# A change to a kernel

A Trainium2 kernel in Tile. Each change is traced through the code before it is run; then its result is given, and at the end why.

## The inputs

From the reference program:

~~~python
D_MODEL = 1024
BATCH = 1
SEQ = 256
DEPTH = 1
N_META = 16
DN_HEADS = 4
DN_HEAD_DIM = 128
DN_WIDTH = DN_HEADS * DN_HEAD_DIM
DN_CONV = 4
DN_CHUNK = 64
SB_HEADS = 8
SB_HEAD_DIM = 64
SB_WIDTH = SB_HEADS * SB_HEAD_DIM
SB_BLOCK = 128
N_BRANCH = 2
IN_COLS = 4 * DN_WIDTH + 2 * DN_HEADS + 3 * SB_WIDTH + N_BRANCH * D_MODEL
SPLIT_POINTS = [3 * DN_WIDTH, 4 * DN_WIDTH, 4 * DN_WIDTH + DN_HEADS, 4 * DN_WIDTH + 2 * DN_HEADS,
                4 * DN_WIDTH + 2 * DN_HEADS + 3 * SB_WIDTH]
COL_DN_V0 = 2 * DN_WIDTH
COL_SB_V0 = 4 * DN_WIDTH + 2 * DN_HEADS + 2 * SB_WIDTH
N_GROUPS = 4
EXPERTS_PER_GROUP = 8
TOP_K_IN_GROUP = 2
EXPERT_FF = 256
DEEPNORM_ALPHA = (2.0 * DEPTH) ** 0.25
DEEPNORM_BETA = (8.0 * DEPTH) ** -0.25
LN_EPS = 1e-5
RMS_EPS = 1e-6
kernel_name = "hybrid_gdn_stickbreak_hiermoe_block"
~~~

The reference program's inputs, by name, type and shape:

~~~text
x: float32 [1, 256, 1024]
meta_tokens: float32 [16, 1024]
ln_emb_g: float32 [1024]
ln_emb_b: float32 [1024]
w_in: float32 [1, 1024, 5640]
b_gate: float32 [1, 2, 1024]
dn_conv_w: float32 [1, 4, 1536]
dn_a_log: float32 [1, 4]
dn_dt_bias: float32 [1, 4]
dn_norm_g: float32 [1, 128]
w_branch_dn: float32 [1, 512, 1024]
w_branch_sb: float32 [1, 512, 1024]
w_out: float32 [1, 1024, 1024]
ln1_g: float32 [1, 1024]
ln1_b: float32 [1, 1024]
router_group_w: float32 [1, 1024, 4]
router_group_b: float32 [1, 4]
router_expert_w: float32 [1, 4, 1024, 8]
router_expert_b: float32 [1, 4, 8]
expert_w_gate: float32 [1, 4, 8, 1024, 256]
expert_w_up: float32 [1, 4, 8, 1024, 256]
expert_w_down: float32 [1, 4, 8, 256, 1024]
ln2_g: float32 [1, 1024]
ln2_b: float32 [1, 1024]
~~~

## The kernel

This version passes the check below. Parts that the changes do not touch are left out, as marked.

~~~python
from contextlib import ExitStack
import concourse.bass as bass
import concourse.tile as tile
from concourse import mybir
from concourse._compat import with_exitstack
F32 = mybir.dt.float32
F32R = mybir.dt.float32r
BF16 = mybir.dt.bfloat16
I32 = mybir.dt.int32
U32 = mybir.dt.uint32
AF = mybir.ActivationFunctionType
ALU = mybir.AluOpType
AX = mybir.AxisListType
PSUM = bass.MemoryType.PSUM
P = 128
D = 1024
KT = 8
NM = 16
NT = 256
L = NM + NT
HD = 4
HS = 8
NG = 4
EG = 8
NE = NG * EG
FF = 256
CAP = 64
NSLOT = 2 * NT
EXU = 11
EXL = 2
EXD = 2
NB = 4
ND = 2
POOLQ = (5, 7, 9, 11, 13, 15)
WB = 3
WR = 3
DVE_SUB = (6, 8, 10)
OVJ = 13
NW1 = 10
NW2 = 12
LN_EPS = 1e-5
RMS_EPS = 1e-6
ALPHA = 2.0 ** 0.25
NEG = -1.0e30
def f32(ap):
    return ap.bitcast(F32)
def bc(ap, shape):
    return ap.broadcast_to(shape)
def weave(fill, *chains):
    done = [0.0] * len(chains)
    live = [True] * len(chains)
    for _ in fill:
        for i, (g, n) in enumerate(chains):
            done[i] += n
            while live[i] and done[i] >= 1.0:
                done[i] -= 1.0
                live[i] = next(g, "end") != "end"
def drain(g):
    for _ in g:
        pass
@with_exitstack
def block_kernel(ctx: ExitStack, tc: tile.TileContext, io, out, dbg=None):
    nc = tc.nc
    V, A, G, T, S = nc.vector, nc.scalar, nc.gpsimd, nc.tensor, nc.sync
    ctx.enter_context(tc.manual_schedule(engines={mybir.EngineType.Pool}))
    A.preload_act_table_set("silu_and_others")
    const = ctx.enter_context(tc.tile_pool(name="const", bufs=1))
    psp_cm = tc.tile_pool(name="psp", bufs=1, space=PSUM)
    psp = psp_cm.__enter__()
    PB = {"acc": 2, "gd": 3, "sb": 3}
    def ps(tag, name):
        return psp.tile([P, 512], F32, tag=tag, bufs=PB[tag], name=name)
    def v4(t):
        return t.rearrange("p (h t) -> p h t", h=HD)
    late_cm = tc.tile_pool(name="late", bufs=1)
    lt = late_cm.__enter__()
    br_cm = tc.tile_pool(name="br", bufs=1)
    br = br_cm.__enter__()
    ht_cm = tc.tile_pool(name="ht", bufs=1)
    ht = ht_cm.__enter__()
    x0_cm = tc.tile_pool(name="x0", bufs=1)
    x0 = x0_cm.__enter__()
    xt = [x0.tile([P, D], F32, name=f"x{i}") for i in range(2)]
    xm = x0.tile([NM, D], F32, name="xm")
    rows = x0.tile([96, P], F32, name="rows")
# ... lines 86 to 93 left out
    NROW = 81
    wba = ht.tile([P, KT, 8], F32, name="wba")
    alog = ht.tile([P, HD], F32, name="alog")
    dtb = ht.tile([P, HD], F32, name="dtb")
    ident = const.tile([P, P], F32, name="ident")
    G.memset(ident, 0.0)
    G.affine_select(ident, ident, pattern=[[-1, P]], compare_op=ALU.not_equal, fill=1.0, base=0, channel_multiplier=1)
    one1 = const.tile([P, 1], F32, name="one1")
    V.memset(one1, 1.0)
    half = ht.tile([P, HD], F32, name="half")
    V.memset(half, 0.5)
    mhalf = const.tile([P, HD], F32, name="mhalf")
    V.memset(mhalf, -0.5)
    le = ht.tile([P, P], F32, name="le")
    G.memset(le, 1.0)
    G.affine_select(le, le, pattern=[[1, P]], compare_op=ALU.is_ge, fill=0.0, base=0, channel_multiplier=-1)
    gt = ht.tile([P, P], F32, name="gt")
    G.memset(gt, 1.0)
    G.affine_select(gt, gt, pattern=[[-1, P]], compare_op=ALU.is_gt, fill=0.0, base=0, channel_multiplier=1)
    ones = ht.tile([P, P], F32, name="ones")
    G.memset(ones, 1.0)
    def same(t, b, n):
        t = t.rearrange("p (r j) -> p r j", j=b)
        G.affine_select(t, t, pattern=[[-b, n // b], [0, b]], compare_op=ALU.is_ge, fill=0.0, base=0, channel_multiplier=1)
        G.affine_select(t, t, pattern=[[b, n // b], [0, b]], compare_op=ALU.is_ge, fill=0.0, base=b - 1, channel_multiplier=-1)
    lem = ht.tile([64, 64], F32, name="lem")
    G.tensor_copy(lem, le[:64, :64])
    same(lem, 16, 64)
    gtm = ht.tile([64, 64], F32, name="gtm")
    G.tensor_copy(gtm, gt[:64, :64])
    same(gtm, 16, 64)
    def norm_stats(xa, n, name):
        st = const.tile([P, 2, 6], F32, name=f"st_{name}", tag="st", bufs=3)
        for i in range(2):
            V.bn_stats(st[:n, i, :], xa[:n, i * 512:(i + 1) * 512])
        return row_stats(st, n, name)
    def row_stats(st, n, name):
        mv = const.tile([P, 2], F32, name=f"mv_{name}", tag="mv", bufs=8)
        V.bn_aggr(mv[:n], st[:n])
        r = const.tile([P, 1], F32, name=f"rs_{name}", tag="rs", bufs=8)
        G.tensor_scalar(r[:n], mv[:n, 1:2], LN_EPS, None, op0=ALU.add)
        G.tensor_tensor(r[:n], r[:n], mhalf[:n, :1], op=ALU.pow)
        return mv, r
    warm = x0.tile([P, 512], F32, name="warm")
# ... lines 138 to 148 left out
    cols = const.tile([P, NROW], F32, name="cols")
# ... lines 150 to 155 left out
    hTh = ht.tile([P, KT, L], F32R, name="hTh")
    hTl = ht.tile([P, KT, L], F32R, name="hTl")
    for k in range(KT):
# ... lines 159 to 161 left out
        hf = x0.tile([P, L], F32, name=f"hf{k}", tag="hf", bufs=3)
# ... lines 163 to 170 left out
    gs_cm = tc.tile_pool(name="gs", bufs=1, reuse_waits="tile")
    mx = gs_cm.__enter__()
    def load_split(src, name, pool=None, bufs=WB, sub=None):
        a, b = src.shape[1:]
        raw, wh, wl = (
            pl_.tile([P, 1024], dt, name=f"{n}_{name}", tag=n, bufs=bf).rearrange("p (a b) -> p a b", a=a)
            for n, dt, pl_, bf in (("wr", F32, lt, WR), ("wh", F32R, pool or lt, bufs), ("wl", F32R, pool or lt, bufs)))
        S.dma_start(raw, src)
        A.copy(wh, raw)
        (sub or V).tensor_sub(wl, raw, f32(wh))
        return wh, wl
    def mm3(pt, lh, ll, rh, rl, first, last):
        T.matmul(pt, lh, rh, start=first, stop=False)
        T.matmul(pt, lh, rl, start=False, stop=False)
        T.matmul(pt, ll, rh, start=False, stop=last)
    w_in = io["w_in"].rearrange("(k p) c -> p k c", p=P)
    todo, split = [], []
    def columns(c0, n, n0, use):
        todo.extend((c0 + j * P, n0, use, j) for j in range(n // P))
# ... lines 190 to 204 left out
    hsel = ht.tile([64, HD], F32, name="hsel")
    lt_ = ht.tile([P, P], F32, name="lt_")
    ltm = ht.tile([64, 64], F32, name="ltm")
    idb = const.tile([P, P], BF16, name="idb")
    ltb = const.tile([P, P], BF16, name="ltb")
    negu = ht.tile([P, P], BF16, name="negu")
    negm = ht.tile([P, P], BF16, name="negm")
    off = {b: ht.tile([P, P], F32, name=f"off{b}") for b in (4, 8, 16, 32, 64, 128)}
    n2 = ht.tile([P, P], F32, name="n2")
    def masks():
        G.memset(hsel, 1.0)
        G.affine_select(hsel, hsel, pattern=[[-16, HD]], compare_op=ALU.is_ge, fill=0.0, base=0, channel_multiplier=1)
        G.affine_select(hsel, hsel, pattern=[[16, HD]], compare_op=ALU.is_ge, fill=0.0, base=15, channel_multiplier=-1)
# ... lines 218 to 223 left out
        G.tensor_scalar(negu, gt, NEG, None, op0=ALU.mult)
# ... lines 225 to 235 left out
        G.affine_select(n2, n2, pattern=[[-1, P]], compare_op=ALU.not_equal, fill=1.0, base=0, channel_multiplier=1)
        yield
    qkv = mx.tile([P, 12, L], F32, name="qkv")
# ... lines 239 to 241 left out
    def conv_use(r):
        def use(pt, j):
            y = qkv[:, r + j, :]
            A.activation(y, pt[:, :L], AF.Identity, scale=ccol(3, r + j))
            for s in (1, 2, 3):
                V.scalar_tensor_tensor(y[:, s:], pt[:, :L - s], ccol(3 - s, r + j), y[:, s:], op0=ALU.mult, op1=ALU.add)
            A.activation(y, y, AF.Silu)
        return use
    zT = mx.tile([P, 4, NT], F32, name="zT")
    def z_use(pt, j):
        A.activation(zT[:, j, :], pt[:, NM:L], AF.Sigmoid)
        V.scalar_tensor_tensor(zT[:, j, :], pt[:, NM:L], ngcol, zT[:, j, :], op0=ALU.mult, op1=ALU.mult)
    odT = [br.tile([P, HD, NT], F32R, name=f"od{n}") for n in "hl"]
    sqT = mx.tile([P, 4, NT], F32, name="sqT")
    skT = mx.tile([P, 4, L], F32, name="skT")
    sv = [mx.tile([P, 512], F32, name=f"sv{i}") for i in range(2)]
    svm = [mx.tile([64, 512], F32, name=f"svm{i}") for i in range(2)]
    for t in svm:
        V.memset(t, 0.0)
    osT = [br.tile([P, 4, NT], F32R, name=f"os{n}") for n in "hl"]
    N0, N1 = NM + P, NM + 2 * P
    wms = [mx.tile([P, 64], F32, name=f"wm{i}") for i in range(2)]
    for w in wms:
        V.memset(w, 0.0)
    def sq_use(pt, j):
        A.copy(sqT[:, j, :], pt[:, NM:L])
    def sk_use(pt, j):
        A.copy(skT[:, j, :], pt[:, :L])
    def sv_use(pt, j):
        t = mx.tile([P, L], F32, name=f"svT{j}", tag="svT", bufs=2)
        A.copy(t, pt[:, :L])
        pt2 = ps("sb", f"psv{j}")
        for i, (n, c0) in enumerate(((P, NM), (P, NM + P), (NM, 0))):
            T.transpose(pt2[:n, i * P:(i + 1) * P], t[:, c0:c0 + n], ident)
        cs = slice(j * P, (j + 1) * P)
        for i in range(2):
            A.copy(sv[i][:, cs], pt2[:, i * P:(i + 1) * P])
            A.copy(svm[i][32 * i:32 * i + NM, cs], pt2[:NM, 2 * P:3 * P])
    gate = br.tile([P, 16, NT], F32, name="gate")
    def gate_use(pt, j):
        A.activation(gate[:, j, :], pt[:, NM:L], AF.Sigmoid, bias=bgcol(j))
# ... lines 283 to 295 left out
    wbh = mx.tile([P, KT, 8], F32R, name="wbh")
    wbl = mx.tile([P, KT, 8], F32R, name="wbl")
# ... lines 298 to 302 left out
    baT = mx.tile([8, 64 + NT], F32, name="baT")
# ... lines 304 to 309 left out
    bb = mx.tile([P, 9], F32, name="bb")
    aa = mx.tile([P, 9], F32, name="aa")
# ... lines 312 to 316 left out
    jm = mx.tile([64, 2, HD], F32, name="jm")
# ... lines 318 to 322 left out
    gg = mx.tile([P, 9], F32, name="gg")
    beta = mx.tile([P, 9], F32, name="beta")
    dec = mx.tile([P, 3, 8], F32, name="dec")
    decm = mx.tile([64, 1], F32, name="decm")
    nedec = mx.tile([P, 8], F32, name="nedec")
# ... lines 328 to 330 left out
    def gating():
        xin = mx.tile([P, 3, 9], F32, name="xin")
# ... lines 333 to 336 left out
        je = mx.tile([64, HD], F32, name="je")
# ... lines 338 to 343 left out
        zz = mx.tile([P, 9], F32, name="zz")
# ... lines 345 to 347 left out
        z2 = mx.tile([P, 9], F32, name="z2")
        V.tensor_mul(z2, zz, zz)
        poly = mx.tile([P, 9], F32, name="poly")
# ... lines 351 to 353 left out
        V.scalar_tensor_tensor(poly, poly, 1.0, zz, op0=ALU.add, op1=ALU.mult)
        V.tensor_scalar_mul(poly, poly, 2.0)
        V.scalar_tensor_tensor(poly, aa, 0.0, poly, op0=ALU.max, op1=ALU.add)
# ... lines 357 to 365 left out
    def invert(n, nh, mtf, name, box):
        bufs = 1 if n == 64 else 2
        def pst(nm):
            return ps("gd", f"{nm}{name}")[:n, :nh * n].rearrange("p (h t) -> p h t", h=nh)
        def level(b):
            mb = mx.tile([n, nh, n], F32R, name=f"mb{b}{name}", tag=f"mb{n}", bufs=2 * bufs)
            G.tensor_tensor(mb, mtf, bc(off[b][:n, None, :n], [n, nh, n]), op=ALU.mult)
            return mb
        pT = mx.tile([n, nh, n], F32R, name=f"pT{name}", tag=f"pT{n}", bufs=bufs)
        pN = mx.tile([n, nh, n], F32R, name=f"pN{name}", tag=f"pN{n}", bufs=bufs)
# ... lines 376 to 383 left out
        while b <= top:
# ... lines 385 to 388 left out
            xo = mx.tile([n, nh, n], F32R, name=f"xo{b}{name}", tag=f"xo{n}", bufs=bufs)
# ... lines 390 to 404 left out
        xo = mx.tile([n, nh, n], F32R, name=f"xo{name}", tag=f"xo{n}", bufs=bufs)
# ... lines 406 to 409 left out
        tT = mx.tile([n, nh, n], F32, name=f"tT{name}", tag=f"mb{n}", bufs=2 * bufs)
# ... lines 411 to 414 left out
    def junk():
        return mx.tile([P, P], F32, name="junk", tag="junk", bufs=2)
    def meta(box):
        kTm = mx.tile([P, 64], F32, name="kTm")
        vTm = mx.tile([P, 64], F32, name="vTm")
# ... lines 420 to 422 left out
        ssm = mx.tile([64, 1], F32, name="ssm")
        A.activation(junk()[:64], pk[:64, :P], AF.Square, accum_out=ssm)
        vsm = mx.tile([64, 1], F32, name="vsm")
        V.tensor_scalar_add(ssm, ssm, RMS_EPS)
        G.tensor_tensor(vsm, ssm, half[:64, :1], op=ALU.pow)
        sm = mx.tile([64, 1], F32, name="sm")
        V.reciprocal(sm, ssm)
        V.tensor_mul(sm, sm, beta[:64, 8:9])
        vscm = mx.tile([64, P], F32, name="vscm")
        coefm = mx.tile([64, 1], F32, name="coefm")
        V.tensor_mul(coefm, sm, decm)
        coef4 = mx.tile([64, HD], F32, name="coef4")
        V.tensor_scalar(coef4, hsel, coefm, None, op0=ALU.mult)
        kdm = mx.tile([64, HD, P], F32, name="kdm")
# ... lines 437 to 439 left out
        am = mx.tile([64, 64], F32, name="am")
# ... lines 441 to 444 left out
        em = mx.tile([64, 64], F32, name="em")
        A.activation(em, pd[:64, :64], AF.Exp)
        V.tensor_mul(em, em, ltm)
        mtfm = mx.tile([64, 1, 64], F32, name="mtfm")
# ... lines 449 to 460 left out
        vpm = mx.tile([64, P], F32, name="vpm")
# ... lines 462 to 465 left out
        St = mx.tile([P, HD, P], F32, name="St0", tag="St", bufs=2)
# ... lines 467 to 469 left out
    def local(c, box):
        tok = slice(NM + c * P, NM + (c + 1) * P)
        Aall = mx.tile([P, HD, P], F32, name=f"Aall{c}", tag="gtmp", bufs=2)
# ... lines 473 to 478 left out
        E = mx.tile([P, HD, P], F32, name=f"E{c}", tag="E", bufs=2)
        A.activation(E, pD, AF.Exp)
        Es = mx.tile([P, HD, P], F32, name=f"Es{c}", tag="gtmp", bufs=2)
# ... lines 482 to 486 left out
        ssk = mx.tile([P, HD], F32, name=f"ssk{c}")
# ... lines 488 to 490 left out
        if c == 0:
            kd = mx.tile([P, HD, P], F32, name=f"kd{c}")
            V.tensor_mul(kd, pk, bc(esuf(c)[:, :, None], [P, HD, P]))
        V.tensor_scalar_add(ssk, ssk, RMS_EPS)
        s = mx.tile([P, HD], F32, name=f"s{c}")
        V.reciprocal(s, ssk[:, :HD])
        V.tensor_mul(s, s, beta[:, 4 * c:4 * c + 4])
        vs = mx.tile([P, HD], F32, name=f"vs{c}")
# ... lines 499 to 503 left out
        mtf = mx.tile([P, HD, P], F32, name=f"mtf{c}", tag="mtf", bufs=2)
# ... lines 505 to 515 left out
        rq = mx.tile([P, HD], F32, name=f"rq{c}")
        for h in range(HD):
            A.activation(junk(), pq[:, h, :], AF.Square, accum_out=rq[:, h:h + 1])
        V.tensor_scalar(rq, rq, RMS_EPS, float(P), op0=ALU.add, op1=ALU.mult)
        G.tensor_tensor(rq, rq, mhalf, op=ALU.pow)
# ... lines 521 to 524 left out
        vsc = mx.tile([P, HD, P], F32, name=f"vsc{c}", tag="vsc", bufs=2)
# ... lines 526 to 532 left out
    def scan_state(c, st, box):
# ... lines 534 to 545 left out
        vt = mx.tile([P, HD, P], F32, name=f"vt{c}", tag="vt", bufs=1)
# ... lines 547 to 551 left out
        o = mx.tile([P, HD, P], F32, name=f"o{c}", tag="gtmp", bufs=2)
        for h in range(HD):
            A.activation(o[:, h, :], pqS[:, h, :], AF.Copy, scale=edec(c)[:, h:h + 1])
        if c == 0:
# ... lines 556 to 558 left out
            Sn = mx.tile([P, HD, P], F32, name=f"St{c + 1}", tag="St", bufs=2)
# ... lines 560 to 567 left out
        sso = mx.tile([P, HD], F32, name=f"sso{c}")
# ... lines 569 to 573 left out
        G.tensor_tensor(sso, sso, mhalf, op=ALU.pow)
# ... lines 575 to 581 left out
        of = mx.tile([P, HD, P], F32, name=f"of{c}", tag="gtmp", bufs=2)
# ... lines 583 to 588 left out
    def both(a, b):
        live = [a, b]
        while live:
            for g in list(live):
                if next(g, "end") == "end":
                    live.remove(g)
            yield
    def delta_net():
        st, boxes = [], ([], [])
        gating()
        yield
        m = meta(st)
        yield from both(both(local(0, boxes[0]), local(1, boxes[1])), m)
        for c in range(2):
            yield from scan_state(c, st, boxes[c])
    def stick_breaking():
        for j in range(4):
            po = ps("sb", f"po{j}")
            for e in range(2):
# ... lines 608 to 613 left out
                sg = mx.tile([P, N0 + N1], F32, name=f"sg{h}", tag="sg", bufs=3)
                kp = mx.tile([P, N0 + N1], F32, name=f"kp{h}", tag="kp", bufs=2)
# ... lines 616 to 629 left out
                wT = mx.tile([P, 3, P], F32, name=f"wT{h}", tag="wT", bufs=2)
                A.copy(wT.rearrange("p a b -> p (a b)"), pw[:, :3 * P])
                wTm = mx.tile([64, P], F32, name=f"wTm{h}", tag="wTm", bufs=2)
# ... lines 633 to 640 left out
            osf = mx.tile([P, NT], F32, name=f"osf{j}", tag="osf", bufs=2)
# ... lines 642 to 658 left out
    ex_cm = tc.tile_pool(name="ex", bufs=1, side="right", reuse_waits="tile")
    ex = ctx.enter_context(ex_cm)
    raw = {}
    units = []
    def unit(name):
        i = (len(units) - EXU - EXD) % (EXU + EXL) if len(units) >= EXU + EXD else EXL
        units.append(name)
        return (mp if i < EXL else ex).tile([P, 2048], F32, name=name, tag="ru", bufs=EXL if i < EXL else EXU)
    def load_pair(j):
        gu = {}
        for e in (2 * j, 2 * j + 1):
            for c in range(2):
                t = gu[e, c] = unit(f"gu{e}{c}").rearrange("p (a k f) -> p a k f", a=2, k=4)
                for i, nm in enumerate(("expert_w_gate", "expert_w_up")):
                    S.dma_start(t[:, i], io[nm][e].rearrange("(p k) f -> p k f", k=KT)[:, 4 * c:4 * c + 4, :])
        for e in (2 * j, 2 * j + 1):
            dn_ = unit(f"dn{e}").rearrange("p (r d) -> p r d", r=2)
            S.dma_start(dn_, io["expert_w_down"][e].rearrange("(p r) d -> p r d", r=2))
            raw[e] = ([gu[e, 0], gu[e, 1]], dn_)
    def load_rows(a, b):
        t = unit(a).rearrange("p (a d) -> p a d", a=2)
        for i, nm in enumerate((a, b)):
            S.dma_start(t[:, i, :], io[nm].partition_broadcast(P))
        return t[:, 0, :], t[:, 1, :]
    tl_cm = tc.tile_pool(name="tl", bufs=1, side="right", reuse_waits="tile")
    tl = tl_cm.__enter__()
    mgT = [tl.tile([P, KT, NT], F32R, name=f"mg{n}") for n in "hl"]
    wr = tl.tile([P, KT, NG + NE], F32, name="wr")
    wrs = const.tile([P, KT, NG + NE], F32, name="wrs")
    wrg = tl.tile([P, KT, NG], F32, name="wrg")
    wre = tl.tile([P, NG, KT, EG], F32, name="wre")
    bias = const.tile([P, NG + NE], F32, name="bias")
    g1, b1 = (const.tile([P, KT], F32, name=f"{n}1") for n in "gb")
# ... lines 692 to 707 left out
    wsum = const.tile([P, NG + NE], F32, name="wsum")
    V.tensor_copy(wsum, pws[:, :NG + NE])
    for f in range(0, KT, 2):
        ws = [(load_split(io[nm][:, f * P:(f + 2) * P].rearrange("(k p) c -> p k c", p=P), f"{nm}{f}"), o_)
              for nm, o_ in (("w_branch_dn", odT), ("w_branch_sb", osT))]
        for j in range(2):
# ... lines 714 to 720 left out
            t0 = tl.tile([P, NT], F32, name=f"m0{f + j}", tag="m0", bufs=2)
            t1 = tl.tile([P, NT], F32, name=f"m1{f + j}", tag="m1", bufs=2)
# ... lines 723 to 728 left out
    wo_cm = tc.tile_pool(name="wo", bufs=1, reuse_waits="tile")
    wo = wo_cm.__enter__()
    xr = [tl.tile([P, D], F32, name=f"xr{i}") for i in range(2)]
    gb = [tl.tile([P, D], F32, name=f"gb{i}", tag="gb", bufs=2) for i in range(2)]
# ... lines 733 to 738 left out
        G.tensor_tensor(xr[i], xr[i], gb[0], op=ALU.mult)
        G.tensor_tensor(xr[i], xr[i], gb[1], op=ALU.add)
    h1 = [const.tile([P, D], F32, name=f"h1_{i}") for i in range(2)]
    lg = const.tile([P, 2, NG + NE], F32, name="lg")
    hv = [h1[t].rearrange("p (q k) -> p k q", k=KT) for t in range(2)]
    norm = []
    def logits(t, h1T):
        for k4 in range(2):
            pt = ps("gd" if k4 else "sb", f"h1T{t}{k4}")
            for k in range(4):
                T.transpose(pt[:, k * P:(k + 1) * P], hv[t][:, 4 * k4 + k, :], ident)
            (V.tensor_copy, A.copy)[k4](h1T[:, 4 * k4:4 * k4 + 4, :], pt.rearrange("p (k t) -> p k t", k=4))
        plg = ps("gd", f"plg{t}")[:, :NG + NE]
        for k in range(KT):
            T.matmul(plg, h1T[:, k, :], wrs[:, k, :], start=k == 0, stop=k == KT - 1)
        mv, r = row_stats(st1[t], P, f"l1{t}")
        nmu, nmr = (const.tile([P, 1], F32, name=f"{n}{t}") for n in ("nmu", "nmr"))
        V.tensor_scalar_mul(nmu, mv[:, 0:1], -1.0)
        V.tensor_mul(nmr, nmu, r)
        V.scalar_tensor_tensor(lg[:, t], wsum, nmu, plg, op0=ALU.mult, op1=ALU.add)
        V.scalar_tensor_tensor(lg[:, t], lg[:, t], r, bias, op0=ALU.mult, op1=ALU.add)
        norm.append((r, nmr))
    st1 = [const.tile([P, 2, 6], F32, name=f"st1{i}") for i in range(2)]
    for n in range(2):
# ... lines 763 to 769 left out
        for t in range(2):
            ts_ = slice(t * P, (t + 1) * P)
            for k in range(KT):
                wh, wl = ws[k // 2]
                mm3(pts[t], mgT[0][:, k, ts_], mgT[1][:, k, ts_], wh[:, k % 2, :], wl[:, k % 2, :], k == 0, k == KT - 1)
            V.scalar_tensor_tensor(h1[t][:, ns], xr[t][:, ns], ALPHA, pts[t], op0=ALU.mult, op1=ALU.add)
            V.bn_stats(st1[t][:, n, :], h1[t][:, ns])
            if n and t == 0:
                logits(t, tl.tile([P, KT, P], F32, name=f"h1T{t}", tag="gb", bufs=2))
# ... lines 779 to 781 left out
    mo = ctx.enter_context(tc.tile_pool(name="mo", bufs=1, reuse_waits="tile"))
    rt_cm = tc.tile_pool(name="rt", bufs=1, reuse_waits="tile")
    rt = rt_cm.__enter__()
    xnh = rt.tile([P, 2, KT, P], F32R, name="xnh")
    xnl = rt.tile([P, 2, KT, P], F32R, name="xnl")
    desc = rt.tile([P, EG], F32, name="desc")
    G.iota(desc, [[-1, EG]], base=EG, channel_multiplier=0, allow_small_or_imprecise_dtypes=True)
    oneb = rt.tile([P, P], BF16, name="oneb")
    G.memset(oneb, 1.0)
    iot = rt.tile([P, NSLOT], F32, name="iot")
    G.iota(iot, [[1, NSLOT]], base=0, channel_multiplier=0, allow_small_or_imprecise_dtypes=True)
    ready = {}
    def split_q(e, q, sub):
        wh, wl = (mo.tile([P, 1024], F32R, name=f"{n}{e}{q}", tag=n, bufs=NB).rearrange("p (a k f) -> p a k f", k=2, a=2) for n in ("wh", "wl"))
        src = raw[e][0][q // 2][:, :, 2 * (q % 2):2 * (q % 2) + 2, :]
        A.copy(wh, src)
        sub.tensor_sub(wl, src, f32(wh))
        ready[e, q] = wh, wl
    quarters = iter([(e, q) for e in range(NE) for q in range(4)])
    def split_next(n, sub):
        for _ in range(n):
            e, q = next(quarters, (NE, 0))
            if e < NE:
                split_q(e, q, G if 4 * e + q in POOLQ else sub)
    ln1 = [mo.tile([P, D], F32, name=f"{n}1r", tag=t_, bufs=ND) for n, t_ in (("g", "dh"), ("b", "dl"))]
    for v, nm in zip(ln1, ("ln1_g", "ln1_b")):
        S.dma_start(v, io[nm].partition_broadcast(P))
    split_next(2, G)
    logits(1, mo.tile([P, KT, P], F32, name="h1T1", tag="xs", bufs=1))
    psp_cm.__exit__(None, None, None)
    psm = ctx.enter_context(tc.tile_pool(name="psm", bufs=1, space=PSUM, reuse_waits="tile"))
    def pm(tag, name):
        return psm.tile([P, 512], F32, tag=tag, bufs=2 if tag == "g" else 1, name=name)
    for t in range(2):
        r, nmr = norm[t]
        A.activation(h1[t], h1[t], AF.Identity, bias=nmr, scale=r)
        A.copy(xnh[:, t], hv[t])
        G.tensor_sub(xnl[:, t], hv[t], f32(xnh[:, t]))
    split_next(NB - 2, G)
    for t in range(2):
        for v, op in zip(ln1, (ALU.mult, ALU.add)):
            G.tensor_tensor(h1[t], h1[t], v, op=op)
    smod = mo.tile([P, 1], F32, name="smod")
    G.iota(smod[:CAP], [[0, 1]], base=0, channel_multiplier=1, allow_small_or_imprecise_dtypes=True)
    G.iota(smod[CAP:], [[0, 1]], base=0, channel_multiplier=1, allow_small_or_imprecise_dtypes=True)
    gl = lg[:, :, :NG]
    def warm_up(src, n, name):
        pwm = pm("g", name)
        for _ in range(n):
            T.matmul(pwm[:src.shape[1], :P], src, ident, start=True, stop=True)
    warm_up(lg.rearrange("p t c -> p (t c)"), NW1, "pwm1")
    def r2(name, n=1):
        return rt.tile([P, 2, n], F32, name=name)
    def argmax(x, n, name):
        m, a, b, o = r2(f"{name}m"), r2(f"{name}a", n), r2(f"{name}b"), r2(f"{name}o", n)
        V.tensor_reduce(m, x, axis=AX.X, op=ALU.max)
        V.tensor_tensor(a, x, bc(m, [P, 2, n]), op=ALU.is_equal)
        V.tensor_mul(a, a, bc(desc[:, None, :n], [P, 2, n]))
        V.tensor_reduce(b, a, axis=AX.X, op=ALU.max)
        V.tensor_tensor(o, a, bc(b, [P, 2, n]), op=ALU.is_equal)
        return m, o
    gm, og = argmax(gl, NG, "g")
    ogx = bc(og[:, :, :, None], [P, 2, NG, EG])
    sl4 = rt.tile([P, 2, NG, EG], F32, name="sl4")
    V.tensor_mul(sl4, lg[:, :, NG:].rearrange("p t (g e) -> p t g e", g=NG), ogx)
# ... lines 847 to 849 left out
    V.scalar_tensor_tensor(s8, o1, NEG, s8, op0=ALU.mult, op1=ALU.add)
    m2, o2 = argmax(s8, EG, "b")
    AA, CW = [], []
    for i, o_ in enumerate((o1, o2)):
        a = rt.tile([P, 2, NG, EG], F32, name=f"as{i}")
        V.tensor_mul(a, ogx, bc(o_[:, :, None, :], [P, 2, NG, EG]))
        AA.append(a.rearrange("p t g e -> p t (g e)"))
    asb = rt.tile([P, 2, NE], BF16, name="asb")
# ... lines 858 to 864 left out
    rkc = rt.tile([P, 3, NE], F32, name="rkc")
# ... lines 866 to 868 left out
    offs = rt.tile([P, NE], F32, name="offs")
    V.tensor_tensor_scan(offs, bc(one1, [P, NE]), cnt, 0.0, op0=ALU.mult, op1=ALU.add)
    V.tensor_sub(offs, offs, cnt)
    pos = rt.tile([P, 2, NE], F32, name="pos")
    V.tensor_add(pos, rk, bc(offs[:, None, :], [P, 2, NE]))
    psel = []
    for i in range(2):
        q, b = rt.tile([P, 2, NE], F32, name=f"q{i}"), r2(f"po{i}")
        V.tensor_mul(q, pos, AA[i])
        V.tensor_reduce(b, q, axis=AX.X, op=ALU.add)
        psel.append(b)
    xp = ctx.enter_context(tc.tile_pool(name="xp", bufs=1, side="right", reuse_waits="tile"))
    XS = xp.tile([P, KT, NSLOT + CAP], F32, name="XS")
    XA = xp.tile([P, KT, 2 * CAP], F32, name="XA")
    S2 = rt.tile([P, 2, NSLOT], F32R, name="S2")
    S1 = [S2[:, t, :] for t in range(2)]
    px = {}
    def gather(c, k, tag):
        pt = px[c, k] = pm(tag, f"px{c}{k}").rearrange("p (k s) -> p k s", k=2)
        for i in range(2):
            for t in range(2):
                s_ = S1[t][:, c * NT:(c + 1) * NT]
                T.matmul(pt[:, i, :], xnh[:, t, k + i, :], s_, start=t == 0, stop=False)
                T.matmul(pt[:, i, :], xnl[:, t, k + i, :], s_, start=False, stop=t == 1)
    def affine(dst, src, k, act):
        if act:
            A.activation(dst, src, AF.Identity, bias=b1[:, k:k + 1], scale=g1[:, k:k + 1])
        else:
            V.tensor_scalar(dst, src, g1[:, k:k + 1], b1[:, k:k + 1], op0=ALU.mult, op1=ALU.add)
    for c in range(2):
        cs_ = slice(c * NT, (c + 1) * NT)
        for t in range(2):
            s_ = S1[t][:, cs_]
            V.tensor_scalar(s_, iot[:, cs_], psel[0][:, t, :], None, op0=ALU.is_equal)
            V.scalar_tensor_tensor(s_, iot[:, cs_], psel[1][:, t, :], f32(s_), op0=ALU.is_equal, op1=ALU.add)
        for k in range(0, KT, 2):
            gather(c, k, ("g", "g", "t", "y")[k // 2] if c else f"y{k // 4}{k // 2 % 2}")
            if c == 0:
                for i in range(2):
                    affine(XA[:, k + i, :], px[c, k][:, i, :2 * CAP], k + i, i)
    offi = mo.tile([1, NE], I32, name="offi")
    V.tensor_copy(offi, offs[:1])
    def slots(e):
        h = e % 2
        hi, lo = slice(CAP * h, CAP * h + CAP), slice(CAP * (1 - h), CAP * (1 - h) + CAP)
        off_ = nc.values_load(offi[0:1, e:e + 1], engines=(mybir.EngineType.Activation, mybir.EngineType.DVE), min_val=0, max_val=CAP if e < 2 else NSLOT) if e else 0
        xs = mo.tile([P, KT, P], F32R, name=f"xs{e}", tag="xs" if e != 1 else "dl", bufs=1 if e != 1 else ND)
        win = (XA if e < 2 else XS)[:, :, bass.ds(off_, CAP)] if e else XA[:, :, :CAP]
        A.copy(xs[:, :, hi], win)
        V.tensor_sub(xs[:, :, lo], win, f32(xs[:, :, hi]))
        return xs, hi, lo
    xs0 = slots(0)
    for c in (1, 0):
        for k in range(KT):
            affine(XS[:, k, c * NT:(c + 1) * NT], px[c, k - k % 2][:, k % 2, :], k, k % 2)
    cmax = rt.tile([1, 1], F32, name="cmax")
    V.tensor_reduce(cmax, cnt[:1], axis=AX.X, op=ALU.max)
    cmi = mo.tile([1, 1], I32, name="cmi")
    V.tensor_copy(cmi, cmax)
    mrk = rt.tile([P, 2, NE], BF16, name="mrk")
    t0 = rt.tile([P, 2, NE], F32, name="mrk0")
    V.scalar_tensor_tensor(t0, rk, 1.0, asb, op0=ALU.add, op1=ALU.mult)
# ... lines 931 to 934 left out
    rkT = mo.tile([NE, NT], BF16, name="rkT")
    A.copy(rkT, prk[:NE, :NT])
    ge, gp, dm = r2("ge", NG), r2("gp"), r2("dm")
    V.tensor_sub(ge, gl, bc(gm, [P, 2, NG]))
    A.activation(ge, ge, AF.Sigmoid, scale=-1.0)
    V.reciprocal(ge, ge)
    V.tensor_scalar_add(ge, ge, -1.0)
    V.tensor_reduce(gp, ge, axis=AX.X, op=ALU.add)
    V.reciprocal(gp, gp)
    V.tensor_sub(dm, m1, m2)
    for i in range(2):
# ... lines 946 to 948 left out
        c = rt.tile([P, 2, NE], F32, name=f"cw{i}")
        V.tensor_mul(c, AA[i], bc(w_, [P, 2, NE]))
        CW.append(c)
    cov = mo.tile([P, 2, NE], F32, name="cov")
    V.tensor_add(cov, CW[0], CW[1])
    V.scalar_tensor_tensor(cov, rk, float(CAP), cov, op0=ALU.is_ge, op1=ALU.mult)
    pcs = pm("y", "pcs")
    for i in range(2):
        q, a = rt.tile([P, 2, NE], F32, name=f"qr{i}"), r2(f"rs{i}")
        V.tensor_mul(q, rk, AA[i])
        V.tensor_reduce(a, q, axis=AX.X, op=ALU.add)
        for t in range(2):
            rh = rt.tile([P, P], F32, name=f"rh{t}{i}", tag="rh", bufs=2)
            V.tensor_scalar(rh.rearrange("p (a s) -> p a s", a=2), bc(iot[:, None, :CAP], [P, 2, CAP]), a[:, t, :], None, op0=ALU.is_equal)
            T.matmul(pcs[:, :NE], rh, CW[i][:, t, :], start=t + i == 0, stop=t + i == 2)
    cs = mo.tile([P, NE // 2], F32, name="cs")
# ... lines 965 to 968 left out
    mp = ctx.enter_context(tc.tile_pool(name="mp", bufs=1, reuse_waits="tile"))
    xsd, pgd, gsd, scd, hid, pyd = {0: xs0}, {}, {}, {}, {}, {}
    def gate_up(e, q):
        xs = xsd[e][0]
        if q == 0:
            pgd[e] = pm("g", f"pg{e}")
        wh, wl = ready.pop((e, q))
        for k in range(2):
            T.matmul(pgd[e], xs[:, 2 * q + k, :], wh[:, :, k, :], start=q + k == 0, stop=False)
            T.matmul(pgd[e], xs[:, 2 * q + k, :], wl[:, :, k, :], start=False, stop=q == 3 and k == 1)
    def gathered(e):
        _, hi, lo = xsd.pop(e)
        pg = pgd.pop(e)
        gl_ = mp.tile([P, 512], F32, name=f"gl{e}", tag="gl", bufs=1)
        A.copy(gl_[hi], pg[lo])
        if e % 2 == 0:
            gsd[e // 2] = mp.tile([P, 512], F32, name=f"gs{e // 2}", tag="gs", bufs=1)
        V.tensor_add(gsd[e // 2][hi], pg[hi], gl_[hi])
    def scatter_rows(j):
        pt = hid[j] = pm("t", f"pt{j}")
        for h in range(2):
            T.matmul(pt[CAP * h:CAP * h + CAP, NT:], bc(idb[:NE, 2 * j + h:2 * j + h + 1], [NE, CAP]), rkT, start=True, stop=True)
        sc = scd[j] = mp.tile([P, NT], F32R, name=f"sc{j}", tag="sc", bufs=2)
        V.tensor_scalar(sc, pt[:, NT:], smod, None, op0=ALU.is_equal)
    def activate(j):
        gs_ = gsd[j]
        sl_ = mp.tile([P, FF], F32, name=f"sl{j}", tag="sl", bufs=1)
        A.activation(sl_, gs_[:, :FF], AF.Silu)
        V.scalar_tensor_tensor(sl_, gs_[:, FF:], cs[:, j:j + 1], sl_, op0=ALU.mult, op1=ALU.mult)
        gsd[j] = sl_
    def turn(j):
        hv = gsd.pop(j).rearrange("p (q r) -> p r q", r=2)
        for r in range(2):
            T.transpose(hid[j][:, r * P:(r + 1) * P], hv[:, r, :], ident)
    def pad(j):
        hh, hl, hf = pads
        src = hid[j][:, :NT].rearrange("p (r s) -> p r s", r=2)
        A.copy(hh[:, :, :CAP], src[:, :, :CAP])
        A.copy(hf[:, :, CAP:], src[:, :, CAP:])
        V.tensor_sub(hl[:, :, :CAP], src[:, :, :CAP], f32(hh[:, :, :CAP]))
    def split_down(j, n):
        wh, wl = (mo.tile([P, 1024], F32R, name=f"{m}{j}{n}", tag=m, bufs=ND).rearrange("p (r d) -> p r d", r=2) for m in ("dh", "dl"))
        src = raw[2 * j][1][:, :, n * 512:(n + 1) * 512]
        A.copy(wh, src)
        G.tensor_sub(wl, src, f32(wh))
        ready[j, n, "d"] = wh, wl
    def down(j, n, i):
        if i == 0:
            pyd[j, n] = pm("g" if n and j == NE // 2 - 1 else "y", f"py{j}{n}")
        py, (hh, hl, hf) = pyd[j, n], pads
        ns = slice(n * 512, (n + 1) * 512)
        if i:
            for r in range(2):
                T.matmul(py, hf[:, r, :], raw[2 * j + 1][1][:, r, ns], start=False, stop=r == 1)
        else:
            wh, wl = ready.pop((j, n, "d"))
            for r in range(2):
                mm3(py, hh[:, r, :], hl[:, r, :], wh[:, r, :], wl[:, r, :], r == 0, False)
    def cut(j, n):
        py = pyd.pop((j, n))
        yh, yl = (mp.tile([P, 512], F32R, name=f"y{q}{j}{n}", tag=f"y{q}", bufs=1) for q in "hl")
        A.copy(yh, py)
        V.tensor_sub(yl, py, f32(yh))
        pyd[j, n] = yh, yl
    def scatter(j, n):
        for p_, part in enumerate(pyd.pop((j, n))):
            for t in range(2):
                T.matmul(y[t][n], scd[j][:, t * P:(t + 1) * P], part, start=j == 0 and not p_, stop=p_ == 1 and j == NE // 2 - 1)
    def overflow(t):
        for k4 in range(2):
            pt = pm("g", f"opt{t}{k4}")
            for k in range(4):
                T.transpose(pt[:, k * P:(k + 1) * P], h1[t].rearrange("p (q k) -> p k q", k=KT)[:, 4 * k4 + k, :], ident)
            V.tensor_copy(XA[:, 4 * k4:4 * k4 + 4, :], pt.rearrange("p (k t) -> p k t", k=4))
        with tc.For_i(0, NE, 1) as e:
            one = bass.ds(e, 1)
            occ = mp.tile([P, 1], F32, name="occ")
            V.tensor_copy(occ, cov[:, t, one])
            og = pm("g", f"og{t}")
            for k in range(KT):
                ogu = f32(mp.tile([P, 512], F32R, name="ogu", tag="yh", bufs=1)).rearrange("p (i f) -> p i f", i=2)
                for i, nm in enumerate(("expert_w_gate", "expert_w_up")):
                    S.dma_start(ogu[:, i], io[nm][one].rearrange("o (p k) f -> p (o k) f", k=KT)[:, k, :])
                T.matmul(og, XA[:, k, :], ogu, start=k == 0, stop=k == KT - 1)
            oh = mp.tile([P, FF], F32, name=f"oh{t}", tag="sl", bufs=1)
            A.activation(oh, og[:, :FF], AF.Silu)
            V.scalar_tensor_tensor(oh, og[:, FF:], occ, oh, op0=ALU.mult, op1=ALU.mult)
            pt = pm("t", f"ot{t}")
            for r in range(2):
                T.transpose(pt[:, r * P:(r + 1) * P], oh.rearrange("p (q r) -> p r q", r=2)[:, r, :], ident)
            oT = mp.tile([P, 512], F32, name=f"oT{t}", tag="gs", bufs=1)[:, :NT].rearrange("p (a b) -> p a b", a=2)
            A.copy(oT.rearrange("p a b -> p (a b)"), pt[:, :NT])
            for n in range(4):
                cs_ = slice(n * 256, (n + 1) * 256)
                odn = f32(mp.tile([P, 512], F32R, name="odn", tag="yl", bufs=1)).rearrange("p (r d) -> p r d", r=2)
                S.dma_start(odn, io["expert_w_down"][one].rearrange("o (p r) d -> p (o r) d", r=2)[:, :, cs_])
                py = pm("y", f"oy{t}{n}")
                for r in range(2):
                    T.matmul(py[:, :256], oT[:, r, :], odn[:, r, :], start=r == 0, stop=r == 1)
                V.scalar_tensor_tensor(h1[t][:, cs_], py[:, :256], 1.0 / ALPHA, h1[t][:, cs_], op0=ALU.mult, op1=ALU.add)
    G.memset(XS[:, :, NSLOT:], 0.0)
    warmed = mp.tile([P, 1], F32, name="warmed")
    al = mp.tile([P, P], F32, name="al")
    G.tensor_scalar(al, ident, ALPHA, None, op0=ALU.mult)
    pads = []
    for n in "hlf":
        q = mp.tile([P, 2, P], F32 if n == "f" else F32R, name=f"hd{n}")
# ... lines 1076 to 1080 left out
    NJ = NE // 2
    A.activation(warmed, one1, AF.Silu)
    xsd[1] = slots(1)
    for j in range(NJ):
        e = 2 * j
        for e_ in (e, e + 2):
            if e_ < NE and e_ not in raw:
                load_pair(e_ // 2)
        if j > 1:
            cut(j - 2, 1)
            pad(j - 1)
        if j == OVJ:
            scatter(j - 2, 1)
            most = nc.values_load(cmi[0:1, 0:1], min_val=0, max_val=NT)
            with tc.If(most > CAP):
                for t in range(2):
                    overflow(t)
        gate_up(e, 0)
        gate_up(e, 1)
        if j == 1:
            turn(0)
            pad(0)
        split_next(2, V)
        gate_up(e, 2)
        if j > 1 and j != OVJ:
            scatter(j - 2, 1)
        gate_up(e, 3)
        split_next(1, V)
        if j:
            split_down(j - 1, 1)
        gathered(e)
        if j:
            xsd[e + 1] = slots(e + 1)
        split_next(1, V)
        if j:
            down(j - 1, 0, 0)
            down(j - 1, 0, 1)
            cut(j - 1, 0)
        if j == NJ - 1:
            scatter(j - 1, 0)
            down(j - 1, 1, 0)
            down(j - 1, 1, 1)
            cut(j - 1, 1)
            scatter(j - 1, 1)
        gate_up(e + 1, 0)
        gate_up(e + 1, 1)
        split_next(2, V)
        gate_up(e + 1, 2)
        gate_up(e + 1, 3)
        scatter_rows(j)
        split_next(1, V)
        if j == NJ - 1:
            split_down(j, 0)
        gathered(e + 1)
        if e + 2 < NE:
            xsd[e + 2] = slots(e + 2)
        activate(j)
        split_down(j, int(j == NJ - 1))
        split_next(1, V)
        if j and j < NJ - 1:
            down(j - 1, 1, 0)
            down(j - 1, 1, 1)
            scatter(j - 1, 0)
        if j:
            turn(j)
        if j == OVJ + 1:
            for t in range(2):
                for n in range(2):
                    T.matmul(y[t][n], al, h1[t][:, n * 512:(n + 1) * 512], start=False, stop=False)
    pad(NJ - 1)
    for i in range(2):
        for n in range(2):
            down(NJ - 1, n, i)
            if i:
                cut(NJ - 1, n)
    for n in range(2):
        scatter(NJ - 1, n)
    ms.__exit__(None, None, None)
    g2, b2 = load_rows("ln2_g", "ln2_b")
    st2 = [const.tile([P, 2, 6], F32, name=f"st2{t}", tag="st", bufs=3) for t in range(2)]
    for n in range(2):
        for t in range(2):
            V.bn_stats(st2[t][:, n, :], y[t][n])
    mv2, nm2, rs2, nr2 = (const.tile([P, 2, w], F32, name=f"{n}2") for n, w in (("mv", 2), ("nm", 1), ("rs", 1), ("nr", 1)))
# ... lines 1165 to 1169 left out
    norm = [(nm2[:, t, :], rs2[:, t, :], nr2[:, t, :]) for t in range(2)]
    half_ = lambda t, n: (t, n, h1[t][:, n * 512:(n + 1) * 512], slice(n * 512, (n + 1) * 512))
    parts_ = [half_(0, 0), half_(0, 1), half_(1, 0)]
    for t, n, o, ns in parts_:
# ... lines 1174 to 1184 left out
_SHAPES = {
# ... lines 1186 to 1191 left out
def kernel(**inputs):
# ... lines 1193 to 1196 left out
    arrays, io = {}, {}
    for name, shape in _SHAPES.items():
        a = np.ascontiguousarray(np.asarray(inputs[name]).reshape(shape))
        arrays[name] = a
        io[name] = nc.dram_tensor(name, shape, mybir.dt.from_np(a.dtype), kind="ExternalInput").ap()
    out = nc.dram_tensor("out", (NT, D), F32, kind="ExternalOutput").ap()
# ... lines 1203 to 1207 left out
~~~

## The check

Each version is built for the chip and then run in the instruction-level simulator with its race detector on. The run must end, and the outputs must be finite and agree with the reference within bounds. A version can fail by a data race, a semaphore race, a deadlock, NaN or inf, wrong values, a read of memory that it has not written, or a refusal by the build. The simulator fills memory that was never written with NaN and refuses most reads of bytes that still belong to an earlier tile. Tile gives a tile its slot at its first write; tiles of one tag take their slots in the order in which the code first writes them, while other ready work may be reordered; a deadlock over slots is found when the kernel is built.

## Change 1, to the kernel above

~~~diff
--- before.py
+++ after.py
@@ -31,7 +31,7 @@
 EXD = 2
 NB = 4
 ND = 2
-POOLQ = (5, 7, 9, 11, 13, 15)
+POOLQ = (7, 9, 11, 13, 15)
 WB = 3
 WR = 3
 DVE_SUB = (6, 8, 10)
@@ -792,7 +792,8 @@
     G.iota(iot, [[1, NSLOT]], base=0, channel_multiplier=0, allow_small_or_imprecise_dtypes=True)
     ready = {}
     def split_q(e, q, sub):
-        wh, wl = (mo.tile([P, 1024], F32R, name=f"{n}{e}{q}", tag=n, bufs=NB).rearrange("p (a k f) -> p a k f", k=2, a=2) for n in ("wh", "wl"))
+        tags = (("wh", NB), ("wl", NB)) if (e, q) not in ((1, 0), (1, 1)) else (("dh", ND), ("dl", ND))
+        wh, wl = (mo.tile([P, 1024], F32R, name=f"{n}{e}{q}", tag=n, bufs=b).rearrange("p (a k f) -> p a k f", k=2, a=2) for n, b in tags)
         src = raw[e][0][q // 2][:, :, 2 * (q % 2):2 * (q % 2) + 2, :]
         A.copy(wh, src)
         sub.tensor_sub(wl, src, f32(wh))
@@ -803,9 +804,6 @@
             e, q = next(quarters, (NE, 0))
             if e < NE:
                 split_q(e, q, G if 4 * e + q in POOLQ else sub)
-    ln1 = [mo.tile([P, D], F32, name=f"{n}1r", tag=t_, bufs=ND) for n, t_ in (("g", "dh"), ("b", "dl"))]
-    for v, nm in zip(ln1, ("ln1_g", "ln1_b")):
-        S.dma_start(v, io[nm].partition_broadcast(P))
     split_next(2, G)
     logits(1, mo.tile([P, KT, P], F32, name="h1T1", tag="xs", bufs=1))
     psp_cm.__exit__(None, None, None)
@@ -818,9 +816,7 @@
         A.copy(xnh[:, t], hv[t])
         G.tensor_sub(xnl[:, t], hv[t], f32(xnh[:, t]))
     split_next(NB - 2, G)
-    for t in range(2):
-        for v, op in zip(ln1, (ALU.mult, ALU.add)):
-            G.tensor_tensor(h1[t], h1[t], v, op=op)
+    split_next(2, G)
     smod = mo.tile([P, 1], F32, name="smod")
     G.iota(smod[:CAP], [[0, 1]], base=0, channel_multiplier=1, allow_small_or_imprecise_dtypes=True)
     G.iota(smod[CAP:], [[0, 1]], base=0, channel_multiplier=1, allow_small_or_imprecise_dtypes=True)
@@ -912,7 +908,10 @@
         h = e % 2
         hi, lo = slice(CAP * h, CAP * h + CAP), slice(CAP * (1 - h), CAP * (1 - h) + CAP)
         off_ = nc.values_load(offi[0:1, e:e + 1], engines=(mybir.EngineType.Activation, mybir.EngineType.DVE), min_val=0, max_val=CAP if e < 2 else NSLOT) if e else 0
-        xs = mo.tile([P, KT, P], F32R, name=f"xs{e}", tag="xs" if e != 1 else "dl", bufs=1 if e != 1 else ND)
+        if e == 1:
+            xs = mp.tile([P, KT, P], F32R, name="xs1", tag="yy", bufs=1)
+        else:
+            xs = mo.tile([P, KT, P], F32R, name=f"xs{e}", tag="xs", bufs=1)
         win = (XA if e < 2 else XS)[:, :, bass.ds(off_, CAP)] if e else XA[:, :, :CAP]
         A.copy(xs[:, :, hi], win)
         V.tensor_sub(xs[:, :, lo], win, f32(xs[:, :, hi]))
@@ -1026,7 +1025,8 @@
                 mm3(py, hh[:, r, :], hl[:, r, :], wh[:, r, :], wl[:, r, :], r == 0, False)
     def cut(j, n):
         py = pyd.pop((j, n))
-        yh, yl = (mp.tile([P, 512], F32R, name=f"y{q}{j}{n}", tag=f"y{q}", bufs=1) for q in "hl")
+        yy = mp.tile([P, KT, P], F32R, name=f"yy{j}{n}", tag="yy", bufs=1).rearrange("p (a b) c -> p a (b c)", a=2)
+        yh, yl = yy[:, 0, :], yy[:, 1, :]
         A.copy(yh, py)
         V.tensor_sub(yl, py, f32(yh))
         pyd[j, n] = yh, yl
@@ -1045,27 +1045,28 @@
             occ = mp.tile([P, 1], F32, name="occ")
             V.tensor_copy(occ, cov[:, t, one])
             og = pm("g", f"og{t}")
-            for k in range(KT):
-                ogu = f32(mp.tile([P, 512], F32R, name="ogu", tag="yh", bufs=1)).rearrange("p (i f) -> p i f", i=2)
+            for k2 in range(0, KT, 2):
+                ogu = f32(mp.tile([P, KT, P], F32R, name="ogu", tag="yy", bufs=1)).rearrange("p (k i f) c -> p i k (f c)", k=2, i=2)
                 for i, nm in enumerate(("expert_w_gate", "expert_w_up")):
-                    S.dma_start(ogu[:, i], io[nm][one].rearrange("o (p k) f -> p (o k) f", k=KT)[:, k, :])
-                T.matmul(og, XA[:, k, :], ogu, start=k == 0, stop=k == KT - 1)
+                    S.dma_start(ogu[:, i], io[nm][one].rearrange("o (p k) f -> p (o k) f", k=KT)[:, k2:k2 + 2, :])
+                for k in range(2):
+                    T.matmul(og, XA[:, k2 + k, :], ogu[:, :, k, :], start=k2 + k == 0, stop=k2 + k == KT - 1)
             oh = mp.tile([P, FF], F32, name=f"oh{t}", tag="sl", bufs=1)
             A.activation(oh, og[:, :FF], AF.Silu)
             V.scalar_tensor_tensor(oh, og[:, FF:], occ, oh, op0=ALU.mult, op1=ALU.mult)
             pt = pm("t", f"ot{t}")
             for r in range(2):
                 T.transpose(pt[:, r * P:(r + 1) * P], oh.rearrange("p (q r) -> p r q", r=2)[:, r, :], ident)
-            oT = mp.tile([P, 512], F32, name=f"oT{t}", tag="gs", bufs=1)[:, :NT].rearrange("p (a b) -> p a b", a=2)
+            oT = mp.tile([P, 512], F32, name=f"oT{t}", tag="gl", bufs=1)[:, :NT].rearrange("p (a b) -> p a b", a=2)
             A.copy(oT.rearrange("p a b -> p (a b)"), pt[:, :NT])
-            for n in range(4):
-                cs_ = slice(n * 256, (n + 1) * 256)
-                odn = f32(mp.tile([P, 512], F32R, name="odn", tag="yl", bufs=1)).rearrange("p (r d) -> p r d", r=2)
+            for n in range(2):
+                cs_ = slice(n * 512, (n + 1) * 512)
+                odn = f32(mp.tile([P, KT, P], F32R, name="odn", tag="yy", bufs=1)).rearrange("p (r d) c -> p r (d c)", r=2)
                 S.dma_start(odn, io["expert_w_down"][one].rearrange("o (p r) d -> p (o r) d", r=2)[:, :, cs_])
                 py = pm("y", f"oy{t}{n}")
                 for r in range(2):
-                    T.matmul(py[:, :256], oT[:, r, :], odn[:, r, :], start=r == 0, stop=r == 1)
-                V.scalar_tensor_tensor(h1[t][:, cs_], py[:, :256], 1.0 / ALPHA, h1[t][:, cs_], op0=ALU.mult, op1=ALU.add)
+                    T.matmul(py, oT[:, r, :], odn[:, r, :], start=r == 0, stop=r == 1)
+                V.scalar_tensor_tensor(h1[t][:, cs_], py, 1.0 / ALPHA, h1[t][:, cs_], op0=ALU.mult, op1=ALU.add)
     G.memset(XS[:, :, NSLOT:], 0.0)
     warmed = mp.tile([P, 1], F32, name="warmed")
     al = mp.tile([P, P], F32, name="al")
@@ -1089,12 +1090,6 @@
         if j > 1:
             cut(j - 2, 1)
             pad(j - 1)
-        if j == OVJ:
-            scatter(j - 2, 1)
-            most = nc.values_load(cmi[0:1, 0:1], min_val=0, max_val=NT)
-            with tc.If(most > CAP):
-                for t in range(2):
-                    overflow(t)
         gate_up(e, 0)
         gate_up(e, 1)
         if j == 1:
@@ -1102,26 +1097,26 @@
             pad(0)
         split_next(2, V)
         gate_up(e, 2)
-        if j > 1 and j != OVJ:
+        if j > 1:
             scatter(j - 2, 1)
         gate_up(e, 3)
-        split_next(1, V)
-        if j:
-            split_down(j - 1, 1)
-        gathered(e)
         if j:
             xsd[e + 1] = slots(e + 1)
-        split_next(1, V)
+            gathered(e)
+            split_down(j - 1, 1)
+            split_next(2, V)
+        else:
+            gathered(e)
+            split_next(2, V)
+        if j == OVJ:
+            most = nc.values_load(cmi[0:1, 0:1], min_val=0, max_val=NT)
+            with tc.If(most > CAP):
+                for t in range(2):
+                    overflow(t)
         if j:
             down(j - 1, 0, 0)
             down(j - 1, 0, 1)
             cut(j - 1, 0)
-        if j == NJ - 1:
-            scatter(j - 1, 0)
-            down(j - 1, 1, 0)
-            down(j - 1, 1, 1)
-            cut(j - 1, 1)
-            scatter(j - 1, 1)
         gate_up(e + 1, 0)
         gate_up(e + 1, 1)
         split_next(2, V)
@@ -1129,32 +1124,39 @@
         gate_up(e + 1, 3)
         scatter_rows(j)
         split_next(1, V)
-        if j == NJ - 1:
-            split_down(j, 0)
         gathered(e + 1)
+        activate(j)
         if e + 2 < NE:
             xsd[e + 2] = slots(e + 2)
-        activate(j)
-        split_down(j, int(j == NJ - 1))
+        split_down(j, 0)
         split_next(1, V)
-        if j and j < NJ - 1:
+        if j:
             down(j - 1, 1, 0)
             down(j - 1, 1, 1)
             scatter(j - 1, 0)
-        if j:
             turn(j)
+        if j == 3:
+            ln1 = load_rows("ln1_g", "ln1_b")
+        if j in (5, 6):
+            for v, op in zip(ln1, (ALU.mult, ALU.add)):
+                G.tensor_tensor(h1[j - 5], h1[j - 5], v, op=op)
         if j == OVJ + 1:
             for t in range(2):
                 for n in range(2):
                     T.matmul(y[t][n], al, h1[t][:, n * 512:(n + 1) * 512], start=False, stop=False)
-    pad(NJ - 1)
-    for i in range(2):
-        for n in range(2):
-            down(NJ - 1, n, i)
-            if i:
-                cut(NJ - 1, n)
-    for n in range(2):
-        scatter(NJ - 1, n)
+    j = NJ - 1
+    pad(j)
+    cut(j - 1, 1)
+    split_down(j, 1)
+    down(j, 0, 0)
+    scatter(j - 1, 1)
+    down(j, 0, 1)
+    cut(j, 0)
+    down(j, 1, 0)
+    scatter(j, 0)
+    down(j, 1, 1)
+    cut(j, 1)
+    scatter(j, 1)
     ms.__exit__(None, None, None)
     g2, b2 = load_rows("ln2_g", "ln2_b")
     st2 = [const.tile([P, 2, 6], F32, name=f"st2{t}", tag="st", bufs=3) for t in range(2)]
~~~

### Trace

1. The hunks in order.
- `POOLQ` loses 5.
- `split_q` puts quarters (1,0) and (1,1) in tags "dh"/"dl" (bufs 2) instead of "wh"/"wl" (bufs 4).
- The early `ln1` tiles in dh/dl and their DMAs go. The two h1 passes are replaced by `split_next(2, G)`.
- `xs1` moves from "dl" in `mo` to the new tag "yy" in `mp`, bufs 1.
- `cut` replaces tags yh and yl by the halves of one "yy" tile.
- `overflow`: `ogu` and `odn` use "yy" at double size, `oT` uses "gl", and the loops are halved.
- The If block moves after `gathered(e)`. The j == NJ-1 special cases go.
- `slots(e + 1)` comes before `gathered(e)`, and `activate(j)` before `slots(e + 2)`.
- `load_rows("ln1_g", "ln1_b")` runs at j=3, with Pool multiply and add at j=5 and 6.
- A new tail follows the loop.

2. Quarter counts. Before the loop there are now 2+2+2 = 6 quarters: 0..3 in wh/wl and 4, 5 in dh/dl. Each j adds 2+2+2+1+1 = 8 while quarters are left, the same as before. While quarters are left, the last quarter by the end of j is 8j+13, expert 2j+3. `load_pair(e_ // 2)` with e_=e+2 has set raw[2j+3] by then. Quarters 4 and 5 read raw[1], which the same `load_pair(0)` sets as raw[0]; the old first `split_next(2, G)` already needed that. Quarter 5 still gets G through `sub`, so its removal from `POOLQ` changes nothing for it.

3. Does a lead of six quarters with four slots deadlock? At j=0, quarters 6, 7 reuse slots 0, 1 after `gate_up(0,0)`, `gate_up(0,1)`. Quarters 8, 9 reuse slots 2, 3. Quarters 10, 11 want the slots of 6, 7, whose readers `gate_up(1,2)`, `gate_up(1,3)` come later in the code. Quarter 12 wants that of 8, read by `gate_up(2,0)` at j=1. Those matmuls need quarters 6, 7 and 8, xs1, xs2 and a "g" bank. None of these needs quarters 10 and later. On ACT, `A.copy(gl_...)` and the copy into xs2 stand behind the blocked copy in the code. Pool is under `manual_schedule`; likely ready ACT work may pass it. There is a wait here, but no cycle on ACT, DVE or PE.

4. Pool keeps code order. The relevant order is quarter 7, 9, 11, `split_down(0,0)`, 13, 15, `split_down(0,1)`. Quarter 11 waits for `gate_up(1,3)`, which needs Pool's quarter 7, earlier. Quarter 13 waits for `gate_up(2,1)`, which needs quarter 9, earlier. Quarter 15 waits for `gate_up(2,3)`, which needs quarter 11, earlier. Every wait points back on Pool.

5. dh/dl. Quarters 4 and 5 fill both slots. `split_down(0, 0)` needs `gate_up(1,0)` done and `split_down(0, 1)` needs `gate_up(1,1)`; both are ahead in code. In a middle trip, `split_down(j, 0)` follows `down(j-1,0,0)`, whose `ready.pop` ends that slot's use. In the tail, `split_down(15,1)` takes the slot of (14,1), read by `down(14,1,0)` at the end of j=15. The shape is 1024 elements in both uses.

6. "yy", one slot. xs1 is read by `gate_up(1, q)` at j=0. At j=1 comes `cut(0,0)`, then `scatter(0,0)` at its end. At j=2, `cut(0,1)`, `scatter(0,1)`, `cut(1,0)`, `scatter(1,0)`. In the tail: `cut(14,1)`, `scatter(14,1)`, `cut(15,0)`, `scatter(15,0)`, `cut(15,1)`, `scatter(15,1)`. Each writer follows the last reader of its predecessor. The view "p (a b) c -> p a (b c)" with a=2 gives halves of 512 elements. The size is 4096 bytes against 2048+2048 before, so `mp` does not grow.

7. PSUM. "y" has one bank: `down(j-1,0)` is cut, then `down(j-1,1)` is cut at the next trip's start. In the tail, `cut(14,1)` precedes `down(15,0,0)`, and (15,1) takes "g". The four y accumulators keep `start=j == 0 and not p_`, one bank each; all (14,·) and (15,·) scatters appear once, with stop only at 15. The Trainium skill's PSUM page says a `first_mm` clears the whole bank on the quadrants written; no two groups share one of these accumulator banks, so no bits are lost. "t" is free for `scatter_rows(j)` because `pad(j-1)` comes first, and at j=1 `turn(0)`, `pad(0)` precede it.

8. `gathered(e)` after `slots(e+1)`: `xsd.pop(e)` has another key. xs slot reuse waits on `gate_up(e,3)`, already in code. `sl` is released by `turn(j-1)` before `activate(j)`; `gs` by `activate(j-1)`. sc has two slots, and sc13 ends with `scatter(13,1)` at j=15 before sc15 is written.

9. The unit rotation gains one ru tile at j=3, with a period of 13. ln1's slot came from dn5, last read by `down(2,1,1)` in the same trip, earlier in code. Its next tenant is 13 units on: pair 5 (6), pair 6 (6), then gu14 chunk 0, issued at the start of j=6. That DMA waits for the Pool operations at the end of j=6. Do those need gu14? Pool first performs the subs of `split_down(5,1)` and `split_down(6,0)`, which need dn10 and dn12, loaded in earlier trips, and slots freed by `down(4,1,0)` and `down(5,0,0)`. Gate_up of experts 12 and 13 uses quarters up to 55; gu14 is first used by quarter 56. So gu14 merely arrives late.

10. h1 readers. `xnh` and `xnl` copy h1 before ln1 in both versions, and `affine` applies g1, b1 for the experts. The finished h1 is needed by `overflow` (j=13) and `al` (j=14), after j=5 and j=6. `G.tensor_tensor` has SBUF operands only.

11. `overflow` at its new place. "yy" is free after `scatter(11,1)`; "gl" after `V.tensor_add`; "sl" after `turn(12)`; "t" after `pad(12)`; "y" after `cut(11,1)`. gs13 is live, and `oT` no longer takes "gs". `ogu` is (k=2, i=2, f=2)×128, so `ogu[:, :, k, :]` is [128,2,256] into 512 columns, the form `gate_up` already uses; its two DMAs cover all of it. `odn` is [128,2,512], and the py matmul fills 512 fp32, one bank.

12. The If is a discrete unit. Quarters 112, 113 stand before it in code, yet want the slots of 108, 109, read by `gate_up(27,0)`, `gate_up(27,1)` after it. Must they issue before the If? In the earlier version, pair 14's sixth load stood before the If while dn24 and dn25 were still held: 6+2 held, 5 of 13 free, 6 wanted. Its release came only after the If, and that version builds. That load, whose slot was not free, was therefore likely placed after the block; whether the copies for 112 and 113 can follow likewise is not shown.

13. Weighing. No missing write, illegal operand, shared bank or backward slot cycle was found. The riskiest access is the quarter write that runs ahead of its wh slot, above all around the If; it closes because gate_up(27,0) and gate_up(27,1) need only quarters 108 and 109. The remaining doubt is a slot deadlock at build. The forecast is a pass.

Verdict before the run: it passes the check (chance of passing: 75 in 100).

### Result

The version deadlocked.

~~~text
DeadlockException: Deadlock detected!
Tile wh30_3851 (needed by I-3853, InstTensorCopy from kernel.py::798) is waiting for a slot of tag 'wh' of pool 'mo' (bufs=4); all of that tag's slots are held by wh20_3813, wh21_3817, wh22_3830, wh23_3834.
Tile gu61_4051 (needed by I-4052, InstDMACopy from kernel.py::673) is waiting for a slot of tag 'ru' of pool 'ex' (bufs=11); all of that tag's slots are held by dn0_3299, dn1_3301, dn2_3315, dn3_3317, dn4_3895, dn5_3897, gu30_3309, gu31_3312, gu40_3883, gu51_3892, gu60_4048.
Tile gu90_4224 (needed by I-4225, InstDMACopy from kernel.py::673) is waiting for a slot of tag 'ru' of pool 'mp' (bufs=2); all of that tag's slots are held by gu41_3886, gu50_3889.
If the tiles on a line above must be live at the same time, raise bufs= for their tag or give some of them another tag.
  line 1205, in kernel: with tile.TileContext(nc) as tc:
~~~

## Trying a fix

The wh line names quarter 12 (`wh30`) waiting on quarters 8 to 11. Their earliest release is `gate_up(2, 0)` at j=1, which needs xs2. In code, quarter 12's `A.copy` stands before `slots(2)`, whose `values_load` runs on ACT and DVE. No xs2 or "g" wait is printed, so that load is likely held behind the blocked copy; step 3 let it pass. The two ru lines are likely loads queued behind this stall. The change set it off with a third pre-loop `split_next(2, G)`: lead six, while every trip still issues eight quarters into four wh slots. dh/dl lend room to quarters 4 and 5 only. A repair must return the lead to four once those are used; withholding two at j=0 keeps the early quarters and also clears quarters 112 and 113 before the If.

~~~diff
--- before.py
+++ after.py
@@ -1096,5 +1096,5 @@
             turn(0)
             pad(0)
-        split_next(2, V)
+        split_next(2 if j else 0, V)
         gate_up(e, 2)
         if j > 1:
~~~

Trip 0 then issues quarters 6 to 11, each after the `gate_up` that frees its slot; quarter 12 follows `gate_up(2, 0)`. Later trips up to j=14 issue eight, ending at 8j+11, and j=15 issues the last four, so all 128 quarters still appear before use. Only quarters through 111 precede the If. The dh/dl order and space totals stay unchanged. The remaining risk is a second fault in the moved `ln1` load, the "yy" slot or `overflow`, which the build had not reached; their recounted slot waits point backward, so passing is likely. Chance of passing: 80 in 100.

The patched version passed the check.

The run confirms that withholding two quarters at j=0 removes the deadlock and that the moved `ln1` load, the "yy" slot and `overflow` pass the build. It does not show that `values_load` held xs2 back; that stays an inference, and the patched version was not run on a chip. The patch cures the fault for the check. It gives up the lead of six from the third `gate_up` of j=0 on; quarters 4 and 5 keep their place in dh/dl. The sentence "A repair must return the lead to four" is too strict: the message itself names more `bufs=` or another tag as other ways out, and neither was tried.

## Why change 1 failed

The rule comes from the slot order: with four wh slots, a refill that stands in the code after the reader of the quarter four places earlier in that tag waits only on earlier code. Standing before that reader is not by itself a deadlock: quarters 10 and 11 did so, and the message shows them (`wh22`, `wh23`) holding slots. The original kernel kept this with four quarters split ahead and four slots, so the reader that frees each refill's slot stood earlier in the code. Reading the two dh quarters returns nothing to wh, so nothing later in the loop would have restored that distance.

On a chip. The build stops while the instructions are being ordered, so no program exists and nothing reaches a chip.

The trace in hindsight. Step 3 met the fault and closed it wrongly: it said that "ready ACT work may pass it. There is a wait here, but no cycle". But the loop stands under `manual_schedule` for PE, Activation and DVE too, so ready ACT work keeps code order there. The step also treated 10 and 11 like 12. Their readers use xs1, written before the loop, so only PE had to go on.

Step 4 followed Pool alone: quarter 13 also depends on xs2, through `gate_up(2,1)`. Step 5 noted that dh/dl is filled by 4 and 5, but not what that means for the "wh" count in the rest of the loop.

Step 9's fixed rotation of 13 units is false: the message shows dn0 with dn5, and dn1 with gu60, each 13 units apart, held at once. A tile takes any free slot of its tag, and gu14 need not wait for ln1's slot.

Step 12's statement that work without a slot is placed after the If is only inferred from one load of the earlier version. The failing build stopped first, and the patched version has no such quarter before the If, so no run tested it for the copies. Its count of "6+2 held" takes in the two units of gu26, whose quarters 104 to 107 the earlier version splits at j=12; those two lie in `mp`, so `ex` still has 5 of its 11 slots free for six loads. Step 13's denial of a "backward slot cycle" falls with step 3. Its claim that `gate_up(27,0)` and `gate_up(27,1)` "need only quarters 108 and 109" is false too: both also read xs27 and need a "g" bank.

To carry over. When a change puts some prefetched tiles in another tag, recount for the original tag how many refills the code issues before the reader that frees their slot. If that reader needs any work that the code issues after the refill on the same engine, and `manual_schedule` fixes that engine's order, do not rely on reordering to break the wait.
